# A change to a kernel

A Trainium2 kernel in raw Bass. Each change is traced through the code before it is run; then its result is given, and at the end why.

## The inputs

From the reference program:

~~~python
D_MODEL = 2048
BATCH = 1
SEQ = 512
DEPTH = 1
CHUNK = 64
Q_BLOCK = 128
D_MIX = D_MODEL
FOX_WIDTH = D_MIX // 2
GLA_WIDTH = D_MIX - FOX_WIDTH
FOX_HEAD_DIM = 128
FOX_HEADS = FOX_WIDTH // FOX_HEAD_DIM
GLA_HEADS = 4
GLA_DV = GLA_WIDTH // GLA_HEADS
GLA_DK = GLA_DV // 2
GLA_KEY_WIDTH = GLA_HEADS * GLA_DK
GLA_GATE_RANK = 16
GLA_GATE_TEMP = 16.0
D_FF = 4 * D_MODEL
N_MOD = 6
EPS = 1e-6
IN_SIZES = (FOX_WIDTH, FOX_WIDTH, FOX_WIDTH, FOX_HEADS,
            GLA_KEY_WIDTH, GLA_KEY_WIDTH, GLA_WIDTH, GLA_GATE_RANK, GLA_WIDTH)
IN_OFFSETS = tuple(int(o) for o in np.cumsum(IN_SIZES)[:-1])
D_IN_PROJ = int(sum(IN_SIZES))
kernel_name = "hymba_fox_gla_sandwich_adaln_block"
_drawn_inputs = setup_inputs
def setup_inputs(seed: int = 0) -> dict:
    key = jax.random.key(seed)
    ks = jax.random.split(key, 20)
    nrm = lambda k, shape, s: jax.random.normal(k, shape, jnp.float32) * s
    gain = lambda k, shape: 1.0 + nrm(k, shape, 0.02)
    L = DEPTH
    return {
        "x": nrm(ks[0], (BATCH, SEQ, D_MODEL), 1.0),
        "c": nrm(ks[1], (BATCH, D_MODEL), 1.0),
        "w_ada": nrm(ks[2], (L, D_MODEL, N_MOD * D_MODEL), 0.5 * D_MODEL ** -0.5),
        "b_ada": nrm(ks[3], (L, N_MOD * D_MODEL), 0.02),
        "g_pre_mix": gain(ks[4], (L, D_MODEL)),
        "g_post_mix": gain(ks[5], (L, D_MODEL)),
        "w_in": nrm(ks[6], (L, D_MODEL, D_IN_PROJ), D_MODEL ** -0.5),
        "b_fgate": 2.0 + nrm(ks[7], (L, FOX_HEADS), 0.1),
        "w_gla_a2": nrm(ks[8], (L, GLA_GATE_RANK, GLA_KEY_WIDTH), GLA_GATE_RANK ** -0.5),
        "b_gla_a2": nrm(ks[9], (L, GLA_KEY_WIDTH), 0.02),
        "g_fox_out": gain(ks[10], (L, FOX_HEADS, FOX_HEAD_DIM)),
        "g_gla_out": gain(ks[11], (L, GLA_HEADS, GLA_DV)),
        "w_out": nrm(ks[12], (L, D_MIX, D_MODEL), D_MIX ** -0.5),
        "g_pre_mlp": gain(ks[13], (L, D_MODEL)),
        "g_post_mlp": gain(ks[14], (L, D_MODEL)),
        "w_mlp_in": nrm(ks[15], (L, D_MODEL, D_FF), D_MODEL ** -0.5),
        "w_mlp_out": nrm(ks[16], (L, D_FF, D_MODEL), D_FF ** -0.5),
    }
def setup_inputs(seed=0):
    import zlib
    import numpy as np
    out = dict(_drawn_inputs(seed))
    spreads = {}
    factors = {'g_pre_mix': 6.624,
     'g_post_mix': 21.421,
     'b_fgate': 6.149,
     'b_gla_a2': 8.0,
     'g_fox_out': 200.0,
     'g_gla_out': 70.855,
     'g_pre_mlp': 84.828,
     'g_post_mlp': 106.097}
    for name, (base, spread) in spreads.items():
        noise = np.random.default_rng([zlib.crc32(name.encode()), seed]).standard_normal(out[name].shape)
        drawn = base * np.exp(spread * noise) if base else spread * noise
        out[name] = __import__('jax').numpy.asarray(drawn.astype(out[name].dtype))
    for name, factor in factors.items():
        out[name] = (out[name] * factor).astype(out[name].dtype)
    return out
~~~

## The kernel

This version passes the check below. Parts that the changes do not touch are left out, as marked.

~~~python
from contextlib import ExitStack
import numpy as np
import concourse.bass as bass
from concourse import mybir
F32 = mybir.dt.float32
F32R = mybir.dt.float32r
ALU = mybir.AluOpType
ACT = mybir.ActivationFunctionType
AX_X = mybir.AxisListType.X
P = 128
KIB = 1024
def build_block(nc, x, c, w_ada, b_ada, g_pre_mix, g_post_mix, w_in, b_fgate, w_gla_a2, b_gla_a2,
                g_fox_out, g_gla_out, w_out, g_pre_mlp, g_post_mlp, w_mlp_in, w_mlp_out, out):
    _, SEQ, D = x.shape
    KT = D // P
    TB = SEQ // P
    FOX_HEADS, FOX_DIM = g_fox_out.shape[1:]
    GLA_HEADS, GLA_DV = g_gla_out.shape[1:]
    RANK, GLA_KEYS = w_gla_a2.shape[1:]
    GLA_DK = GLA_KEYS // GLA_HEADS
    FOX_WIDTH = FOX_HEADS * FOX_DIM
    GLA_WIDTH = GLA_HEADS * GLA_DV
# ... lines 23 to 29 left out
    FF_COL = 3 * FOX_WIDTH
    GQ_COL = FF_COL + FOX_HEADS
    GK_COL = GQ_COL + GLA_KEYS
    GV_COL = GK_COL + GLA_KEYS
    GA_COL = GV_COL + GLA_WIDTH
    GR_COL = GA_COL + RANK
    TILES = 6
    FOX_GROUPS = FOX_HEADS // 2
    GROUPS = FOX_GROUPS + GLA_HEADS
    QA, QB, KA, KB, VA, VB = range(6)
# ... lines 40 to 52 left out
    SHIFT_M, SCALE_M, GATE_M, SHIFT_F, SCALE_F, GATE_F = [n * D for n in range(6)]
    Q_FOX = KT
# ... lines 55 to 59 left out
    w_in_t = w_in[0].rearrange("(k p) n -> p k n", p=P)
# ... lines 61 to 63 left out
    with ExitStack() as ctx:
        base = 16512
        R_A = base
        R_B = R_A + 64 * KIB
        R_C = R_B + 32 * KIB
        R_G = R_C + 48 * KIB
        R_T = R_G + 12 * KIB
        R_AD = R_G + 32 * KIB
# ... lines 72 to 96 left out
        grp = at("grp", [P, TILES, SEQ], R_G)
        y = at("y", [P, TB, D], R_G)
        am_item = [at(f"am_item{s}", [P, 2, 2, 512], (R_AD, R_AD + 8 * KIB, R_G, R_G + 8 * KIB)[s]) for s in range(4)]
        am_acc = [at(f"am_acc{s}", [P, 2, 512], (R_T + 12 * KIB, R_GG + 4 * KIB)[s]) for s in range(2)]
        rows_a = at("rows_a", [6 * KT, P], R_G + 16 * KIB)
        rows_c = at("rows_c", [KT, P], R_B)
        rows_b = at("rows_b", [20, P], R_G + 16 * KIB + 512)
        wm_raw = at("wm_raw", [P, KT, 40], R_T + 8 * KIB)
        wm_hi = at("wm_hi", [P, KT, 40], R_GG, F32R)
        wm_lo = at("wm_lo", [P, KT, 40], R_G + 17 * KIB, F32R)
        f_z = at("f_z", [40, SEQ], R_T + 4 * KIB)
# ... lines 108 to 134 left out
        def small(name, shape):
            t = at(name, shape, k_at[0])
            size = 4
            for n in shape[1:]:
                size *= n
            k_at[0] += (size + 31) // 32 * 32
            return t
        ident = small("ident", [P, P])
# ... lines 143 to 145 left out
        cols_a = small("cols_a", [P, 6 * KT])
        cols_b = small("cols_b", [P, 20])
        mod_a = small("mod_a", [P, KT])
        mod_b = small("mod_b", [P, KT])
        c_act = small("c_act", [P, KT])
        ga_t = small("ga_t", [RANK, SEQ])
        a2h = small("a2h", [RANK, P])
        b_fg = small("b_fg", [40, 1])
        cumq = small("cumq", [P, TB, FOX_HEADS])
        neg_half = small("neg_half", [P, 16])
        ss = small("ss", [P, 16])
        ms = small("ms", [P, 16])
        rstd = small("rstd", [P, 16])
# ... lines 159 to 164 stand in the diff
        pair = [ctx.enter_context(nc.psum_tensor(f"pair{b}", [P, 2, 512], F32)) for b in range(4)]
        bank = [pair[b // 2][:, b % 2, :] for b in range(8)]
        BA, BB = bank[6], bank[7]
        cum_dram = nc.dram_tensor("cum_scratch", (FOX_HEADS, SEQ), F32, kind="Internal").ap()
        x1_dram = nc.dram_tensor("x1_scratch", (SEQ, D), F32, kind="Internal").ap()
        x1_t = x1_dram.rearrange("(t p) d -> p t d", p=P)
        hid_dram = nc.dram_tensor("hid_scratch", (FBS - 2, P, 14, 2 * HALF), F32, kind="Internal").ap()
        def sem(name):
            return ctx.enter_context(nc.semaphore(name))
        x_in = [sem(f"x_in{t}") for t in range(TB)]
        rows_in = sem("rows_in")
        c_in = sem("c_in")
        bfg_in = sem("bfg_in")
        wm_in = sem("wm_in")
        w_in_s = [sem("w_in0"), sem("w_in1")]
        ada_in = [sem(f"ada_in{u}") for u in range(2)]
        am_in = [sem(f"am_in{s}") for s in range(4)]
# ... lines 182 to 193 left out
        ev_act = sem("ev_act")
        ev_dve = sem("ev_dve")
        consts = sem("consts")
        rows_tr = sem("rows_tr")
        c_tr = sem("c_tr")
        cols_ready = sem("cols_ready")
        ce_ready = sem("ce_ready")
        c_ready = sem("c_ready")
# ... lines 202 to 207 left out
        wm_zero = sem("wm_zero")
# ... lines 209 to 211 left out
        fz_abs = sem("fz_abs")
        fz_ln = sem("fz_ln")
        cum_ready = sem("cum_ready")
# ... lines 215 to 220 stand in the diff
        ada_acc = [sem("ada_acc0"), sem("ada_acc1")]
        ada_sum = sem("ada_sum")
        ada_col = sem("ada_col")
# ... lines 224 to 226 left out
        fox_v_tr = sem("fox_v_tr")
        fox_v_tok = sem("fox_v_tok")
        fox_qk = sem("fox_qk")
        fox_bias_ready = sem("fox_bias_ready")
        fox_max = sem("fox_max")
# ... lines 232 to 296 left out
        def arrived_group(r, mm):
            return 16 * GROUP_DMAS * (r * (MM_G // 2) + mm // 2 + 1)
        def arrived_out(cg, mm):
# ... lines 300 to 305 stand in the diff
        unit_at = [(q, dc, q) for q in range(UNITS // 2 - 2) for dc in range(2)]
        unit_at += [(6, 0, 6), (7, 0, 7), (7, 1, 7), (6, 1, 8)]
        PAIR_OF = [0, 1, 2, 3, 4, 5, 6, 7, 6]
# ... lines 309 to 311 left out
        HID_SLOT = (0, 6, 2, 4, 5, 3, 1)
# ... lines 313 to 360 left out
        block = ctx.enter_context(nc.Block())
        @block.sync
        def _(sp):
# ... lines 364 to 366 left out
            def load_fox(r, mm, wait=True):
                if wait:
                    slot_free(r * MM_G + mm)
                dst = group_view(w_raw[mm % 2])
                for k in range(2):
                    src = w_in_t[:, 2 * mm + k, 0:3 * FOX_WIDTH].rearrange("p (s n) -> p s n", s=3)
# ... lines 373 to 376 left out
            def load_gla(h, mm):
                slot_free((FOX_GROUPS + h) * MM_G + mm)
                dst = group_view(w_raw[mm % 2])
                k = slice(2 * mm, 2 * mm + 2)
                for t, col, width in ((GQ, GQ_COL, GLA_DK), (GK, GK_COL, GLA_DK), (GV0, GV_COL, GLA_DV),
                                      (GR0, GR_COL, GLA_DV)):
                    sp.dma_start(dst[:, :, t * P:t * P + width],
                                 w_in_t[:, k, bass.ds(h * width + col, width)]).then_inc(w_in_s[mm % 2], 16)
# ... lines 385 to 398 left out
            def load_m2(u, role):
                dst = v_raw[raw_at[u][role]]
                f_half, d_half = ((0, 0), (1, 0), (1, 1), (0, 1))[role]
                col = d_half * (D // 2) + unit_at[u][1] * 512
# ... lines 403 to 406 left out
            def load_hidden(o):
                q = hid_at[o]
                for h, block in enumerate(blocks_of(PAIR_OF[o // 7])):
                    src = hid_dram[block].rearrange("p (l s) n -> p l s n", l=2)[:, :, HID_SLOT[o % 7], :]
                    sp.dma_start(hid_part(hid_r[h], q).bitcast(F32), src).then_inc(hop_in[q], 16)
# ... lines 412 to 415 left out
            def load_ada(summed, col_a, col_b):
                for u, col in enumerate((col_a, col_b)):
                    sp.wait_ge(ada_acc[u], summed)
                    sp.dma_start(ada0[u][:, :, :], w_ada_t[:, :, bass.ds(col, P)]).then_inc(ada_in[u], 16)
            def load_mod_f(q, k):
                load_ada(q, k * P + SCALE_F, k * P + SHIFT_F)
            def load_gate(q, k, col, g_post):
                load_ada(q, k * 2 * P + col, k * 2 * P + col + P)
                sp.wait_ge(ada_col, q)
                sp.dma_start(bg_bc[:, 0, :], b_ada[0:1, bass.ds(k * 2 * P + col, 2 * P)].to_broadcast([P, 2 * P]))\
# ... lines 426 to 436 stand in the diff
                    sp.dma_start(am_item[n % 4][:, :, part, :], w_ada_t[:, k, col + cols:col + cols + 512])\
# ... lines 438 to 468 stand in the diff
                if n >= 13 and n % 4 == 1:
                    load_fox(0, (n - 5) // 4)
            load_fox(0, MM_G - 1)
            def load_cumb(f):
                sp.wait_ge(ev_act, 3 * f + 1)
# ... lines 474 to 477 left out
            with sp.Fori(1, FOX_GROUPS) as r:
# ... lines 479 to 493 left out
            with sp.Fori(0, GLA_HEADS - 1) as h:
                for mm in range(MM_G):
                    load_gla(h + 1, mm)
                    if mm == 0:
                        sp.wait_ge(ev_act, 3 * (FOX_GROUPS + h) + 1)
# ... lines 499 to 541 left out
            for u in range(UNITS):
                n = 7 * u
                group = unit_at[u][2]
                first = u == 0 or unit_at[u - 1][2] != group
# ... lines 546 to 578 left out
            for half in range(2):
                sp.wait_ge(o_ready, TB + half)
                sp.dma_start(out_t[:, 1, half * D // 2:(half + 1) * D // 2], v_raw[raw_at[UNITS][ROLE_OF_T[1]]][:, half, :])\
                    .then_inc(out_done, 16)
            sp.wait_ge(out_done, 16 * (TB + 1))
        @block.tensor
        def _(pe):
            def split_mm(dst, a, b, start, stop, onto=False):
                pe.matmul(dst, a[0], b[0], start=start, stop=False, skip_group_check=onto)
                pe.matmul(dst, a[0], b[1], start=False, stop=False, skip_group_check=onto)
                return pe.matmul(dst, a[1], b[0], start=False, stop=stop, skip_group_check=onto)
            def group_steps(r, first, slot, misc_step=None):
                for k in range(KT):
                    s, m = (k // 2) % 2, r * MM_G + k // 2
                    hi, lo = group_view(w_hi[s])[:, k % 2, :], group_view(w_lo[s])[:, k % 2, :]
                    if first:
                        slot(2 * k)
                    if k % 2 == 0:
                        pe.wait_ge(hi_done, m + 1)
                        pe.wait_ge(lo_done, m + 1)
                    if first:
                        pe.wait_ge(mod_lo, k + 1)
                        misc_step(k)
                    for b in range(TILES):
                        if k == 0 and not first:
                            pe.wait_ge((ev_act, ev_dve)[b % 2], r * 3 - 2 + b // 2)
                        cols = slice(b * P, b * P + P)
                        last = split_mm(bank[b][:, :], (hi[:, cols], lo[:, cols]),
                                        (in_hi[:, k, :], in_lo[:, k, :]), k == 0, k == KT - 1)
                        if k == KT - 1 and b < TILES - 1:
                            last.then_inc(tile_sum, 1)
                        if b == TILES - 1 and k % 2:
                            last.then_inc(w_used, 1)
                        if not first and b == 2:
                            slot(2 * k)
                    if not first:
                        slot(2 * k + 1)
            def ada_columns(q, dst):
                pe.wait_ge(ada_acc[0], q + 1)
                pe.wait_ge(ada_acc[1], q + 1)
                pe.matmul(dst[:, 0:1], acc[:, 0:P], ones[:, 0:1], start=True, stop=True)
                pe.matmul(dst[:, 1:2], acc[:, P:2 * P], ones[:, 0:1], start=True, stop=True).then_inc(ada_sum, 1)
            def ada_rows(q, dst):
                pe.wait_ge(ada_acc[0], q + 1)
                pe.wait_ge(ada_acc[1], q + 1)
                pe.matmul(dst[:, 0:2 * P], ones[:, :], acc[:, :], start=True, stop=True).then_inc(ada_sum, 1)
            def fox_slot(s, f):
                if s == 0:
                    pe.wait_ge(ev_act, 3 * f + 3)
                    pe.wait_ge(ev_dve, 3 * f + 3)
                    for t in range(TB):
                        last = pe.transpose(BB[:, t * P:t * P + P], grp[:, VA, t * P:t * P + P], ident[:, :])
                    last.then_inc(fox_v_tr, 1)
                if s == 1:
                    pe.wait_ge(fox_max, 8 * f + 1)
                    for t in range(TB):
                        last = pe.transpose(BA[:, t * P:t * P + P], grp[:, VB, t * P:t * P + P], ident[:, :])
                    last.then_inc(fox_v_tr, 1)
                if s % 3 == 0 and s // 3 < 8:
                    j = s // 3
                    i = j % TB
                    if j:
                        pe.wait_ge(fox_max, 8 * f + j)
                    if j == 1:
                        pe.wait_ge(fox_v_tok, 2 * f + 2)
                    if j == 0:
                        pe.wait_ge(ada_col, 3 * f + Q_FOX)
                    q_tile, k_tile = (QA, KA) if j < TB else (QB, KB)
                    pe.matmul(BA[:, 0:(i + 1) * P], grp[:, q_tile, i * P:i * P + P], grp[:, k_tile, 0:(i + 1) * P],
                              start=True, stop=True).then_inc(fox_qk, 1)
                if s % 3 == 2 and s // 3 < 8:
                    j = s // 3
                    pe.wait_ge(fox_exp, 8 * f + j + 1)
                    if j == 0:
                        pe.wait_ge(fox_v_tok, 2 * f + 1)
                    else:
                        pe.wait_ge(fox_out, 9 * f + j)
                    for t in range(j % TB + 1):
                        last = pe.transpose(BB[:, t * P:t * P + P], prob[:, t * P:t * P + P], ident[:, :])
                    last.then_inc(fox_p_tr, 1)
                if s % 3 == 1 and 4 <= s <= 25:
# ... lines 660 to 662 left out
                    if j == 0:
                        pe.wait_ge(fox_v_tok, 2 * f + 2)
# ... lines 665 to 676 left out
            def gla_slot(s, h, ada, last_head=False):
                if s == 0:
                    pe.wait_ge(ev_act, 3 * (h + FOX_GROUPS) + 3)
                    pe.wait_ge(ev_dve, 3 * (h + FOX_GROUPS) + 3)
                    pe.wait_ge(a2_in, 16 * (h + 1))
                    pe.wait_ge(fox_out, 9 * FOX_GROUPS)
                    pe.wait_ge(fox_max, 8 * FOX_GROUPS)
                    pe.wait_ge(ada_col, ada)
                    pe.matmul(BA[:, :], a2h[:, :], ga_t[:, :], start=True, stop=True).then_inc(gla_z, 1)
# ... lines 686 to 699 left out
                if s in (10, 13):
                    if s == 10:
                        pe.wait_ge(gla_k_tok, h + 1)
                    else:
                        pe.wait_ge(ada_col, ada + 1)
# ... lines 705 to 722 left out
                if s in (23, 24):
                    if s == 23:
                        pe.wait_ge(gla_norm, h + 1)
                        if not last_head:
                            pe.wait_ge(ada_col, ada + 2)
                    half = s - 23
                    for t in range(TB):
                        last = pe.transpose((BA, BB)[half][:, t * P:t * P + P],
                                            g_o[:, t, half * P:half * P + P], ident[:, :])
                    last.then_inc(gla_o_tr, 1)
                if s == 30 and not last_head:
                    pe.wait_ge(gla_cat, 2 * h + 1)
                    ada_rows(ada + 2, BA)
            pe.wait_ge(consts, 1)
            pe.wait_ge(c_in, 16)
            pe.transpose(BB[:, 0:KT], rows_c[:, :], ident[0:KT, 0:KT]).then_inc(c_tr, 1)
# ... lines 739 to 744 stand in the diff
                if k >= TILES:
                    pe.wait_ge((xt_act, xt_dve)[k % 2], (k - TILES) // 2 + 1)
# ... lines 747 to 766 stand in the diff
            def misc_step(k):
                if k == 0:
                    pe.wait_ge(wm_hid, 1)
                    pe.wait_ge(wm_lod, 1)
                last = split_mm(BB[0:40, :], (wm_hi[:, k, :], wm_lo[:, k, :]), (in_hi[:, k, :], in_lo[:, k, :]),
# ... lines 772 to 774 left out
            group_steps(0, True, start_slot, misc_step)
            FOX_ADA = {14: 0, 23: 1, 31: 2}
            def fox_ada_slot(s, f):
                if s in FOX_ADA:
                    j = min(s // 3, 7)
                    pe.wait_ge(fox_max, 8 * f + j + 1)
                    ada_columns(3 * f + (FOX_ADA[s] + Q_FOX), BA)
            def fox_slots(f):
                def slot(s):
                    if s - 1 in FOX_ADA:
                        pe.wait_ge(ada_col, 3 * f + (FOX_ADA[s - 1] + Q_FOX + 1))
# ... lines 786 to 798 stand in the diff
                group_steps(h + (FOX_GROUPS + 1), False, lambda s: gla_slot(s, h, h * 3 + Q_GLA))
            def out_steps(cg):
                steps = [(k, t) for k in range(KT) for t in range(TB)]
                if cg == CG - 1:
                    steps = steps[:KT * TB // 2] + [(k, t) for t in range(TB) for k in range(KT // 2, KT)]
                for k, t in steps:
# ... lines 805 to 811 left out
                    if k == 0:
                        if cg == 0:
                            pe.wait_ge((ev_act, ev_dve)[t % 2], GROUPS * 3 - 2 + t // 2)
                        elif cg == 1:
                            pe.wait_ge(ev_act, GROUPS * 3)
                            pe.wait_ge(ev_dve, GROUPS * 3)
                            pe.wait_ge(gla_cat, 2 * GLA_HEADS)
                        else:
                            pe.wait_ge(y_mul, (cg - 2) * TB + t + 1)
                            if t == TB - 1:
                                pe.wait_ge(ada_col, Q_GF - 3 + cg)
# ... lines 823 to 879 left out
            for i, (n, h) in enumerate(halves):
                u, p = n // 7, n % 7
                _, dc, group = unit_at[u]
                first = u == 0 or unit_at[u - 1][2] != group
# ... lines 884 to 889 left out
                if u and first and h == 0:
                    done, count = hid_arrived(o)
# ... lines 892 to 921 left out
        def _(act):
# ... lines 923 to 951 left out
            def fox_slot(s, f):
# ... lines 953 to 962 left out
                if s % 3 == 1 and s // 3 < 8:
                    j = s // 3
                    n = (j % TB + 1) * P
                    act.wait_ge(fox_max, 8 * f + j + 1)
# ... lines 967 to 972 left out
                if s % 3 == 0 and 3 <= s <= 24:
# ... lines 974 to 978 left out
                    act.activation(prob_t[:, 0:n], BB[:, 0:n], ACT.Copy).then_inc(fox_p_tok, 1)
            def fox_bias(f, j):
                i, head = j % TB, 2 * f + j // TB
                if j:
                    act.wait_ge(fox_max, 8 * f + j)
                act.activation(bias[:, 0:(i + 1) * P], cumb[j // TB][:, 0:(i + 1) * P], ACT.Identity,
                               scale=-1.0, bias=cumq[:, i, bass.ds(head, 1)]).then_inc(fox_bias_ready, 1)
            def gla_slot(s, h):
                if s == 2:
                    act.wait_ge(gla_abs, h + 1)
                    act.activation(g_e[:, :], g_e[:, :], ACT.Exp)
                    act.drain()
                    act.activation(g_e[:, :], g_e[:, :], ACT.Ln, bias=1.0).then_inc(gla_ln, 1)
                if s in (2, 4):
                    half = s // 2 - 1
                    act.wait_ge(gla_v_tr, 2 * h + s // 2)
                    act.activation(gv_tok[:, :, half * P:half * P + P],
                                   BB[:, :].rearrange("p (t d) -> p t d", t=TB), ACT.Copy).then_inc(gla_v_tok, 1)
                if s == 5:
# ... lines 998 to 1001 left out
                    act.activation(sig, grp[:, GR0:GR1 + 1, :], ACT.Exp, scale=-1.0).then_inc(gla_sig_e, 1)
                if s == 8:
                    act.wait_ge(gla_k_tr, h + 1)
                    act.activation(kd_tok[:, :, :], BA[:, :].rearrange("p (t d) -> p t d", t=TB), ACT.Copy)\
                        .then_inc(gla_k_tok, 1)
                if s in (17, 18):
                    n = s - 17
                    act.wait_ge(gla_o, 2 * h + n + 1)
# ... lines 1010 to 1015 stand in the diff
            for t in range(TB):
                act.wait_ge(x_in[t], 16)
# ... lines 1018 to 1023 stand in the diff
            act.wait_ge(x_tr, KT)
            act.wait_ge(xt_dve, KT // 2)
            def first_hi(m):
                act.wait_ge(w_in_s[m], arrived_group(0, m))
                act.activation(w_hi[m][:, NARROW], w_raw[m][:, NARROW], ACT.Copy).then_inc(hi_done, 1)
            def modulate(k):
                act.wait_ge(am_col, k // 4 + 1)
                act.activation(in_tmp[:, k, :], xn_t[:, k, :], ACT.Identity, scale=mod_a[:, k:k + 1],
                               bias=mod_b[:, k:k + 1]).then_inc(mod_tmp, 1)
                act.wait_ge(mod_tmp, k + 1)
                act.activation(in_hi[:, k, :], in_tmp[:, k, :], ACT.Copy).then_inc(mod_hi, 1)
            act.wait_ge(wm_in, 32)
            act.activation(wm_hi[:, :, :], wm_raw[:, :, :], ACT.Copy).then_inc(wm_hid, 1)
# ... lines 1037 to 1046 left out
            act.drain()
            act.activation(f_a[32:40, :], f_a[32:40, :], ACT.Ln, bias=1.0).then_inc(fz_ln, 1)
            split_hi(MM_G, arrived_group(1, 0), 0, NARROW)
            evict_group(0, True)
# ... lines 1051 to 1057 stand in the diff
                if k < 12:
                    act.wait_ge(w_used, (GROUPS - 1) * MM_G + k // 2 + 1)
                    if k == 0:
                        act.wait_ge(fox_out, 9 * FOX_GROUPS)
                    if k >= FOX_HEADS:
                        act.wait_ge(gla_cat, k + 1 - FOX_HEADS)
                act.activation(in_hi[:, k, :], cat[:, k, :], ACT.Copy).then_inc(cat_hi, 1)
# ... lines 1065 to 1174 left out
            def hid_tile(hf, t):
                first = 6 + 2 * (t // 2)
# ... lines 1177 to 1192 left out
            def raw_ready(u, p):
                if p in (P1, P3, P2):
                    done, count = raw_arrived(u, {P1: B11, P3: B22, P2: B21}[p])
# ... lines 1196 to 1211 left out
            def square_out(k):
                t, cg, done, count = SQUARES[k]
# ... lines 1214 to 1216 left out
                part = (y_t2, y_t1)[t // 2][:, t % 2, cg, :]
# ... lines 1218 to 1221 left out
            SQUARES = []
# ... lines 1223 to 1227 left out
            t, cg, done, count = SQUARES[-1]
# ... lines 1229 to 1252 left out
        def _(dve):
# ... lines 1254 to 1289 left out
            def gate_row(q, k, src, k0=0):
                dve.wait_ge(bg_in, 32 * (k + k0 + 1))
                dve.wait_ge(ada_sum, q + 1)
                part = gg[:, bass.ds(k * 2 * P, 2 * P)]
# ... lines 1294 to 1343 left out
            def gla_slot(s, h, ada, last_head=False):
# ... lines 1345 to 1388 left out
                if s == 18:
                    dve.wait_ge(gla_o_tok, 2 * h + 2)
                    for t in range(TB):
                        last = dve.tensor_tensor_reduce(g_junk[:, :], g_o[:, t, :], g_o[:, t, :], 1.0 / GLA_DV, EPS,
                                                        ALU.mult, ALU.add, ms[:, t:t + 1])
                        if t < TB - 1:
                            dve.drain()
# ... lines 1396 to 1403 left out
                if s in (24, 25):
                    half = s - 24
                    dve.drain()
# ... lines 1407 to 1414 left out
            dve.drain()
            dve.reciprocal(c_act[:, :], c_act[:, :])
            dve.drain()
            dve.tensor_tensor(c_act[:, :], c_act[:, :], BB[:, 0:KT], ALU.mult).then_inc(c_ready, 1)
            dve.drain()
            def add_am(n):
                block, i = n // 8, n % 8
                total = am_acc[block % 2][:, :, :]
                dve.wait_ge(am_in[n % 4], 32 * (n // 4 + 1))
                if i == 0 and block >= 2:
                    dve.wait_ge(am_sum, block - 1)
                for kk in range(2):
                    k = 2 * i + kk
                    item, c_k = am_item[n % 4][:, kk, :, :], c_act[:, k:k + 1]
                    if k:
                        dve.drain()
                        last = dve.scalar_tensor_tensor(total, item, c_k, total, ALU.mult, ALU.add)
# ... lines 1432 to 1439 stand in the diff
            dve.drain()
# ... lines 1441 to 1454 stand in the diff
            def modulated_lo(k, n):
                dve.wait_ge(mod_hi, n + 1)
                dve.tensor_tensor(in_lo[:, k, :], in_tmp[:, k, :], in_hi[:, k, :].bitcast(F32),
# ... lines 1458 to 1461 left out
                                  ALU.subtract).then_inc(lo_done, 1)
            def mod_columns_m(block):
                k = slice(4 * block, 4 * block + 4)
# ... lines 1465 to 1475 stand in the diff
            dve.tensor_tensor(wm_lo[:, :, :], wm_raw[:, :, :], wm_hi[:, :, :].bitcast(F32), ALU.subtract)\
                .then_inc(wm_lod, 1)
            first_lo(0)
            for k in range(KT):
                modulated_lo(k, k)
                if k == 1:
                    first_lo(1)
# ... lines 1483 to 1493 stand in the diff
            dve.sem_inc(ada_col, KT)
            dve.wait_ge(misc_sum, 1)
            dve.wait_ge(bfg_in, 16)
            dve.tensor_scalar(f_z[32:40, :], BB[32:40, :], b_fg[32:40, 0:1], None, ALU.add)
            dve.tensor_copy(ga_t[:, :], BB[0:RANK, :])
            dve.drain()
            dve.scalar_tensor_tensor(f_a[32:40, :], f_z[32:40, :], -1.0, f_z[32:40, :], ALU.mult, ALU.min)\
                .then_inc(fz_abs, 1)
            dve.wait_ge(fz_ln, 1)
            dve.scalar_tensor_tensor(f_a[32:40, :], f_z[32:40, :], 0.0, f_a[32:40, :], ALU.min, ALU.subtract)
            dve.drain()
            dve.wait_ge(consts, 2)
            dve.tensor_tensor_scan(f_z[32:40, :], ones[32:40, 0:1].to_broadcast([8, SEQ]), f_a[32:40, :], 0.0,
                                   ALU.mult, ALU.add).then_inc(cum_ready, 1)
# ... lines 1508 to 1630 left out
            def b12_sums(u, third):
                q = raw_at[u]
                if third:
                    done, count = raw_arrived(u, B22)
# ... lines 1635 to 1638 left out
                else:
                    done, count = raw_arrived(u, B12)
# ... lines 1641 to 1644 left out
            def add_product(n):
                u, p = n // 7, n % 7
                c11, c12, c21, c22 = quarters(unit_at[u][1])
                src = pair[psum_of(u, p)]
# ... lines 1649 to 1653 left out
                def add(dst, first):
# ... lines 1655 to 1727 left out
            for t in range(2):
                dve.wait_ge(o_sq, 15 + t)
                total(t)
                part = y_t2[:, t, 1, :]
# ... lines 1732 to 1738 left out
        def _(pool):
# ... lines 1740 to 1805 left out
            def b22_sums(u):
                q = raw_at[u]
                pool.wait_ge(t_dve, 2 * u + 1)
                done, count = raw_arrived(u, B22)
# ... lines 1810 to 1856 left out
~~~

## The check

Each version is built for the chip and then run in the instruction-level simulator with its race detector on. The run must end, and the outputs must be finite and agree with the reference within bounds. A version can fail by a data race, a semaphore race, a deadlock, NaN or inf, wrong values, a read of memory that it has not written, or a refusal by the build. The simulator fills memory that was never written with NaN and refuses most reads of bytes that still belong to an earlier tile.

## Change 1, to the kernel above

~~~diff
--- before.py
+++ after.py
@@ -159,6 +159,7 @@
         ss4 = small("ss4", [P, 4])
         ss_x = small("ss_x", [P, 8])
         decay = small("decay", [P, NCH])
+        am_tot = small("am_tot", [P, 8])
         assert k_at[0] <= nc.sbuf_usable_end
         C_GPRE, C_SHM, C_SCM, C_SHF, C_SCF, C_GPRE2 = [KT * n for n in range(6)]
         B_A2, B_GFOX, B_GGLA = 0, GLA_HEADS, GLA_HEADS + FOX_HEADS
@@ -215,6 +216,7 @@
         cumq_tr = sem("cumq_tr")
         cumq_ready = sem("cumq_ready")
         am_used = sem("am_used")
+        am_mul = sem("am_mul")
         am_sum = sem("am_sum")
         am_col = sem("am_col")
         ada_mul = [sem("ada_mul_act"), sem("ada_mul_pool")]
@@ -300,6 +302,13 @@
             return RAW_OUT + 16 * (cg * (MM_O // 2) + mm // 2 + 1)
         def arrived_mlp(b, mm):
             return RAW_MLP + 16 * (b * (MM_O // 2) + mm // 2 + 1)
+        AM_PE = [(1, 3, 5, 7)] + [(1, 3, 5)] * 3
+        def on_pe(n):
+            return n % 8 in AM_PE[n // 8]
+        def items_before(n, pe):
+            return sum(on_pe(i) == pe for i in range(n))
+        AM_COL = 192
+        CUMQ = 384
         LAST = FBS - 1
         X, W, Y, Q = range(4)
         UNITS = FBS
@@ -426,11 +435,12 @@
                     .then_inc(bg_in, 16)
                 sp.dma_start(bg_bc[:, 1, :], g_post[0:1, bass.ds(k * 2 * P, 2 * P)].to_broadcast([P, 2 * P]))\
                     .then_inc(bg_in, 16)
-            def as_rows(dst, src, done):
-                sp.dma_start(dst, src.rearrange("o (k p) -> (o k) p", p=P)).then_inc(done, 16)
             def load_am(n):
                 if n >= 4:
-                    sp.wait_ge(am_used, n - 3)
+                    if on_pe(n - 4):
+                        sp.wait_ge(am_mul, items_before(n - 3, True))
+                    else:
+                        sp.wait_ge(am_used, items_before(n - 3, False))
                 cols = 512 * (n // 8)
                 k = slice(2 * (n % 8), 2 * (n % 8) + 2)
                 for part, col in enumerate((SCALE_M, SHIFT_M)):
@@ -438,31 +448,18 @@
                         .then_inc(am_in[n % 4], 16)
             def load_x(t):
                 sp.dma_start(x_raw[:, t, :], x_t[:, t, :]).then_inc(x_in[t], 16)
-            as_rows(rows_c[:, :], c[0:1, :], c_in)
+            sp.dma_start(rows_c[:, :], c[0:1, :].rearrange("o (k p) -> (o k) p", p=P)).then_inc(c_in, 16)
             load_am(0)
             load_x(0)
             load_x(1)
             load_am(1)
             load_x(2)
             load_x(3)
-            load_am(2)
-            load_am(3)
-            for n, src in enumerate((g_pre_mix[0:1, :], b_ada[0:1, SHIFT_M:SHIFT_M + D],
-                                     b_ada[0:1, SCALE_M:SCALE_M + D], b_ada[0:1, SHIFT_F:SHIFT_F + D],
-                                     b_ada[0:1, SCALE_F:SCALE_F + D], g_pre_mlp[0:1, :])):
-                as_rows(rows_a[n * KT:(n + 1) * KT, :], src, rows_in)
-            as_rows(rows_b[B_A2:B_GFOX, :], b_gla_a2, rows_in)
-            sp.dma_start(rows_b[B_GFOX:B_GGLA, :], g_fox_out[0]).then_inc(rows_in, 16)
-            sp.dma_start(rows_b[B_GGLA:20, :], g_gla_out[0].rearrange("h (k p) -> (h k) p", p=P)).then_inc(rows_in, 16)
-            load_am(4)
-            sp.wait_ge(wm_zero, 1)
-            sp.dma_start(wm_raw[:, :, 0:RANK], w_in_t[:, :, GA_COL:GA_COL + RANK]).then_inc(wm_in, 16)
-            sp.dma_start(wm_raw[:, :, 32:32 + FOX_HEADS], w_in_t[:, :, FF_COL:FF_COL + FOX_HEADS]).then_inc(wm_in, 16)
-            sp.dma_start(b_fg[32:40, :], b_fgate.rearrange("o h -> h o")).then_inc(bfg_in, 16)
-            load_am(5)
+            for n in range(2, 5):
+                load_am(n)
             load_fox(0, 0, wait=False)
-            load_am(6)
-            load_am(7)
+            for n in range(5, 8):
+                load_am(n)
             load_fox(0, 1, wait=False)
             for n in range(8, 32):
                 load_am(n)
@@ -739,6 +736,19 @@
             pe.wait_ge(rows_in, 16 * 9)
             pe.transpose(BA[:, 0:6 * KT], rows_a[:, :], ident[0:6 * KT, 0:6 * KT])
             pe.transpose(BA[:, 128:148], rows_b[:, :], ident[0:20, 0:20]).then_inc(rows_tr, 1)
+            pe.wait_ge(c_ready, 1)
+            def am_columns(n):
+                col = AM_COL + 8 * (1 + AM_PE[n // 8].index(n % 8))
+                pe.wait_ge(am_in[n % 4], 32 * (n // 4 + 1))
+                for part in range(2):
+                    for j in range(4):
+                        for kk in range(2):
+                            k = 2 * (n % 8) + kk
+                            last = pe.matmul(BA[:, col + 4 * part + j:col + 4 * part + j + 1],
+                                             am_item[n % 4][:, kk, part, j * P:j * P + P], c_act[:, k:k + 1],
+                                             start=kk == 0, stop=kk == 1)
+                last.then_inc(am_mul, 1)
+            am_columns(1)
             for k in range(KT):
                 if k == 0:
                     pe.wait_ge(xn_ready, TB)
@@ -747,20 +757,25 @@
                 for t in range(TB):
                     last = pe.transpose(bank[k % TILES][:, t * P:t * P + P], x_raw[:, t, k * P:k * P + P], ident[:, :])
                 last.then_inc(x_tr, 1)
+            for n in AM_PE[0][1:]:
+                am_columns(n)
             def start_slot(s):
                 if s == 0:
                     pe.wait_ge(xt_act, KT // 2)
                     pe.wait_ge(xt_dve, KT // 2)
                     pe.wait_ge(cols_ready, 1)
-                    pe.wait_ge(c_ready, 1)
+                if s % 8 and s // 8 < 3:
+                    if s % 8 == 2:
+                        pe.wait_ge(am_col, s // 8 + 1)
+                    am_columns(8 * (s // 8 + 1) + AM_PE[s // 8 + 1][s % 8 // 2 - 1])
                 if s % 8 == 0:
                     block = s // 8
-                    pe.wait_ge(am_used, 8 * (block + 1))
+                    pe.wait_ge(am_used, items_before(8 * (block + 1), False))
                     if block:
                         pe.wait_ge(am_col, block)
                     for part in range(2):
                         for j in range(4):
-                            last = pe.matmul(BA[:, 4 * part + j:4 * part + j + 1],
+                            last = pe.matmul(BA[:, AM_COL + 4 * part + j:AM_COL + 4 * part + j + 1],
                                              am_acc[block % 2][:, part, j * P:j * P + P], ones[:, 0:1],
                                              start=True, stop=True)
                     last.then_inc(am_sum, 1)
@@ -786,13 +801,18 @@
                     fox_slot(s, f)
                     fox_ada_slot(s, f)
                 return slot
-            pe.wait_ge(cum_ready, 1)
-            for t in range(TB):
-                last = pe.transpose(BA[:, t * FOX_HEADS:(t + 1) * FOX_HEADS], f_z[32:40, t * P:t * P + P],
-                                    ident[32:40, 32:40])
-            last.then_inc(cumq_tr, 1)
-            pe.wait_ge(cumq_ready, 1)
-            with pe.Fori(1, FOX_GROUPS) as r:
+            def first_fox_slot(s):
+                if s == 0:
+                    pe.wait_ge(cum_ready, 1)
+                    for t in range(TB):
+                        last = pe.transpose(BA[:, CUMQ + t * FOX_HEADS:CUMQ + (t + 1) * FOX_HEADS],
+                                            f_z[32:40, t * P:t * P + P], ident[32:40, 32:40])
+                    last.then_inc(cumq_tr, 1)
+                if s == 1:
+                    pe.wait_ge(cumq_ready, 1)
+                fox_slots(0)(s)
+            group_steps(1, False, first_fox_slot)
+            with pe.Fori(2, FOX_GROUPS) as r:
                 group_steps(r, False, fox_slots(r - 1))
             group_steps(FOX_GROUPS, False, fox_slots(FOX_GROUPS - 1))
             with pe.Fori(0, GLA_HEADS - 1) as h:
@@ -1010,6 +1030,15 @@
                     act.activation(g_o[:, 2 * n:2 * n + 2, :],
                                    (BA, BB)[n][:, :].rearrange("p (t d) -> p t d", t=2), ACT.Copy,
                                    scale=GLA_DK ** -0.5).then_inc(gla_o_tok, 1)
+            def as_rows(dst, src):
+                act.dma_start(dst, src.rearrange("o (k p) -> (o k) p", p=P)).then_inc(rows_in, 16)
+            for n, src in enumerate((g_pre_mix[0:1, :], b_ada[0:1, SHIFT_M:SHIFT_M + D],
+                                     b_ada[0:1, SCALE_M:SCALE_M + D], b_ada[0:1, SHIFT_F:SHIFT_F + D],
+                                     b_ada[0:1, SCALE_F:SCALE_F + D], g_pre_mlp[0:1, :])):
+                as_rows(rows_a[n * KT:(n + 1) * KT, :], src)
+            as_rows(rows_b[B_A2:B_GFOX, :], b_gla_a2)
+            act.dma_start(rows_b[B_GFOX:B_GGLA, :], g_fox_out[0]).then_inc(rows_in, 16)
+            act.dma_start(rows_b[B_GGLA:20, :], g_gla_out[0].rearrange("h (k p) -> (h k) p", p=P)).then_inc(rows_in, 16)
             act.wait_ge(c_tr, 1)
             act.activation(c_act[:, :], BB[:, 0:KT], ACT.Exp, scale=-1.0).then_inc(ce_ready, 1)
             act.wait_ge(c_ready, 1)
@@ -1018,6 +1047,10 @@
                 if t:
                     act.drain()
                 act.activation(x_junk[:, :], x_raw[:, t, :], ACT.Square, accum_out=ss[:, t:t + 1]).then_inc(x_ss, 1)
+            act.wait_ge(wm_zero, 1)
+            act.dma_start(wm_raw[:, :, 0:RANK], w_in_t[:, :, GA_COL:GA_COL + RANK]).then_inc(wm_in, 16)
+            act.dma_start(wm_raw[:, :, 32:32 + FOX_HEADS], w_in_t[:, :, FF_COL:FF_COL + FOX_HEADS]).then_inc(wm_in, 16)
+            act.dma_start(b_fg[32:40, :], b_fgate.rearrange("o h -> h o")).then_inc(bfg_in, 16)
             for k in range(0, KT, 2):
                 act.wait_ge(x_tr, k + 1)
                 act.activation(xn_t[:, k, :], bank[k % TILES][:, :], ACT.Copy).then_inc(xt_act, 1)
@@ -1051,7 +1084,7 @@
             act.wait_ge(cum_ready, 1)
             act.dma_start(cum_dram, f_z[32:40, :]).then_inc(cum_out, 16)
             act.wait_ge(cumq_tr, 1)
-            act.activation(cumq[:, :, :], BA[:, 0:TB * FOX_HEADS].rearrange("p (t h) -> p t h", t=TB), ACT.Copy)\
+            act.activation(cumq[:, :, :], BA[:, CUMQ:CUMQ + TB * FOX_HEADS].rearrange("p (t h) -> p t h", t=TB), ACT.Copy)\
                 .then_inc(cumq_ready, 1)
             act.wait_ge(cumq_ready, 1)
             def cat_half(k):
@@ -1432,8 +1465,7 @@
                     else:
                         last = dve.tensor_scalar(total, item, c_k, None, ALU.mult)
                 last.then_inc(am_used, 1)
-            for n in range(2):
-                add_am(n)
+            add_am(0)
             dve.wait_ge(rows_tr, 1)
             dve.tensor_copy(cols_a[:, :], BA[:, 0:6 * KT])
             dve.tensor_copy(cols_b[:, :], BA[:, 128:148])
@@ -1441,14 +1473,11 @@
             for col in (C_SCM, C_SCF):
                 last = dve.tensor_scalar(cols_a[:, col:col + KT], cols_a[:, col:col + KT], 1.0, None, ALU.add)
             last.then_inc(cols_ready, 1)
-            for n in range(2, 4):
-                add_am(n)
             for t in range(TB):
                 dve.wait_ge(x_rstd, t + 1)
                 dve.tensor_scalar(x_raw[:, t, :], x_raw[:, t, :], rstd[:, t:t + 1], None, ALU.mult)\
                     .then_inc(xn_ready, 1)
-            for n in range(4, 6):
-                add_am(n)
+            add_am(2)
             for k in range(1, KT, 2):
                 dve.wait_ge(x_tr, k + 1)
                 dve.tensor_copy(xn_t[:, k, :], bank[k % TILES][:, :]).then_inc(xt_dve, 1)
@@ -1465,11 +1494,15 @@
                 def col(first):
                     return cols_a[:, first + 4 * block:first + 4 * block + 4]
                 dve.wait_ge(am_sum, block + 1)
-                dve.tensor_tensor(mod_b[:, k], BA[:, 4:8], col(C_SHM), ALU.add)
-                dve.tensor_tensor(mod_a[:, k], BA[:, 0:4], col(C_SCM), ALU.add)
+                dve.wait_ge(am_mul, items_before(8 * (block + 1), True))
+                parts = BA[:, AM_COL:AM_COL + 8 * (1 + len(AM_PE[block]))].rearrange("p (s c) -> p c s", c=8)
+                dve.tensor_reduce(am_tot[:, :], parts, AX_X, ALU.add)
+                dve.drain()
+                dve.tensor_tensor(mod_b[:, k], am_tot[:, 4:8], col(C_SHM), ALU.add)
+                dve.tensor_tensor(mod_a[:, k], am_tot[:, 0:4], col(C_SCM), ALU.add)
                 dve.drain()
                 dve.tensor_tensor(mod_a[:, k], mod_a[:, k], col(C_GPRE), ALU.mult).then_inc(am_col, 1)
-            for n in range(6, 8):
+            for n in (4, 6):
                 add_am(n)
             mod_columns_m(0)
             dve.wait_ge(wm_hid, 1)
@@ -1483,11 +1516,11 @@
                 if k % 2 and 3 <= k < KT - 1:
                     split_lo((k + 1) // 2, (k + 1) // 2 % 2, NARROW)
                 if k < 12:
-                    for n in range(8 + 2 * k, 10 + 2 * k):
-                        add_am(n)
+                    for i in ((), (0,), (2, 4), (6, 7))[k % 4]:
+                        add_am(8 * (k // 4 + 1) + i)
                 if k % 4 == 3 and k < KT - 1:
                     mod_columns_m(k // 4 + 1)
-            dve.wait_ge(am_used, 32)
+            dve.wait_ge(am_used, items_before(32, False))
             dve.sem_inc(ada_acc[0], KT)
             dve.sem_inc(ada_acc[1], KT)
             dve.sem_inc(ada_sum, KT)
~~~

### Trace

1. Hunks in order.
- `am_tot`, [P, 8] fp32, 32 bytes per partition.
- Semaphore `am_mul`.
- `AM_PE`, `on_pe`, `items_before`, `AM_COL = 192`, `CUMQ = 384`.
- SP: `load_am` waits on `am_mul` or `am_used`; the row, `wm_raw` and `b_fg` loads leave SP.
- PE: wait on `c_ready`, `am_columns(1)` before the x transposes, items 3, 5, 7 after them.
- PE `start_slot`: items of blocks 1 to 3; accumulator sums move to BA columns 192 to 199.
- PE: the `cumq` transposes move into slot 0 of group 1, BA column 384; the loop starts at 2.
- ACT issues the row, `wm_raw` and `b_fg` loads and reads `cumq` from column 384.
- DVE: fewer `add_am` calls; `mod_columns_m` reduces BA parts into `am_tot`; the final count changes.

2. Item division. Block 0 gives PE 1, 3, 5, 7 and DVE 0, 2, 4, 6. Blocks 1 to 3 give PE offsets 1, 3, 5 and DVE 0, 2, 4, 6, 7. DVE issues 0; 2; 4, 6; then at k=1 item 8, k=2 items 10 and 12, k=3 items 14 and 15, and likewise at k=5 to 7 and 9 to 11. Totals are 19 and 13, and 19 + 13 = 32. Each block's first item is on DVE, so `tensor_scalar` still initialises the accumulator.

3. Can a load overwrite an item still in use? `load_am(5)` replaces item 1 and waits `am_mul >= 1`. `load_am(19)` replaces item 15 and waits `am_used >= 9`: DVE items 0, 2, 4, 6, 8, 10, 12, 14, 15. `load_am(31)` replaces 27 and waits for 12 PE items: 1, 3, 5, 7, 9, 11, 13, 17, 19, 21, 25, 27. Both engines consume in ascending order, so each count names the right item. Arrival is `32 * (n // 4 + 1)`, with one item in flight per slot semaphore. This closes.

4. Does the arithmetic agree? A PE item contracts 128 rows for kk=0 with `start=True`, then kk=1 accumulates in the same column. The next column's `start=True` clears bits but leaves data, as the Trainium skill's PSUM page states, and no other BA group is open then. Item 7 uses column 192 + 32 = 224, up to 231. The reduction for block 0 reads 192 to 231; later blocks read 192 to 223. View `p (s c) -> p c s` reduces s to [P, 8]; scale is 0:4 and shift 4:8. A drain separates the reduction from its readers. DVE has one PSUM input, and every column read was written. Values agree.

5. Could the new consumers deadlock? Start: PE item 1 needs only `c_ready` and load 1, neither behind PE work that follows. Load 6 needs DVE item 2, after `xn_ready`; load 7 needs PE item 3, after the transposes. At s=0, PE needs `am_used >= 4`, supplied by 0, 2, 4, 6. Middle: at s=2 it needs `am_col >= 1`, produced from that sum. DVE at k=3 needs fox chunk 2, issued after load 13, which needs PE item 9 at s=2; that precedes PE's wait for `mod_lo` of k=1. At s=8 PE needs `am_used >= 9`, reached with item 15. Its load needs item 11 from s=4.

6. Last trip: fox chunk 6 follows load 29, needing item 25 at s=18. Loads 30 and 31 need DVE item 26 at k=10 and PE item 27 at s=20. The sum at s=24 needs `am_used >= 19`, completed before `mod_columns_m(3)` waits. No cycle appears. That column step also waits for all 13 `am_mul`, so the later `ada_acc` increments release the weight buffers after both engines' reads.

7. Moved DMAs. ACT makes nine increments of 16, and PE still waits `16 * 9`. `wm_in` receives 32 and `bfg_in` 16. The `wm_zero` increment line is left out. `c_in` stays on SP, so the c transpose does not depend on the moved rows. Nothing printed fails here.

8. Is `am_columns(1)` safe beside the row copies? PE transposes rows into BA, increments `rows_tr`, waits for `c_ready` and `am_in[1] >= 32`, then writes BA columns 200 to 207. DVE increments `c_ready` before `add_am(0)`, and only afterwards runs `dve.wait_ge(rows_tr, 1)` and `dve.tensor_copy(cols_a[:, :], BA[:, 0:6 * KT])`, followed by columns 128 to 147. No wait in PE before item 1 covers these reads: `xn_ready` comes after the item, and `cols_ready` is waited on only in `start_slot(0)`.

9. The bytes are disjoint, but BA is one bank, `bank[6]`, and both accesses cover all four quadrants. The Trainium skill's PSUM page says that a TensorE write and a VectorE read in one bank and quadrant at the same time collide even at disjoint columns, and that guarding must go by bank and quadrant. Loads 0 and 1 are separated on SP by x tiles 0 and 1, which makes PE likely late, but DMA issue order orders nothing between PE and DVE. The pair is unordered.

10. Do the other `am_columns` calls share this? Items 3, 5, 7 follow `xn_ready >= TB`, which DVE produces after the row copies. At s=2, 10 and 18, `am_col` orders the preceding column reads. At s=8, 16 and 24, `am_col >= block` does the same. These close; item 1 is the exception.

11. The `cumq` move: slot 0 writes BA 384 to 415 and increments `cumq_tr`, releasing ACT's read. The same slot continues with `fox_slots(0)(0)`: transposes of VA into BB, then the j=0 matmul into BA columns 0 to 127. `cumq_ready` is waited on only at s=1. The `ev_act >= 3` wait concerns evictions that ACT issues before its `cumq` read, and `ada_col >= KT` comes from DVE. So ACT's BA read and PE's BA write are unordered too, again in disjoint columns of one bank. Four transposes stand between them and make overlap in time less likely, without ordering them.

12. Does delaying the transposes block group 1? Its k=0 matmuls for b=0 to 2 wait on evictions of group 0, which ACT issues before `cumq_tr`. DVE's `cum_ready` follows `misc_sum` and `fz_ln`. Static group 1 plus loop trips 2 and 3 plus the final static group preserve all four group calls. No new cycle is visible.

13. Weighing: counts, columns, coverage and liveness hold. The remaining faults are two same-bank pairs, met first at `am_columns(1)` against the `cols_a` and `cols_b` copies, then at `cumq`. Neither has overlapping bytes or a certain overlap in time, so a check by bytes or actual timing could accept them. Since no semaphore orders either bank pair, the forecast is a PSUM bank race at the first pair, with considerable doubt.

Verdict before the run: it fails with a data race (chance of passing: 46 in 100).

### Result

The version failed with a data race.

~~~text
PsumBankConflict: PSUM bank conflict (core 0): DVE READ(pair3) and the earlier PE WRITE(pair3) both use PSUM bank 6, partitions 0-31, and nothing orders them: the earlier instruction is PE instruction #13 and engine DVE is only synchronized with PE instructions through #3.
Prior Instruction I-1724 :  PE Matmult out=[dt.float32@pair3_set+204:[[1024, 128], [1, 1]]] in=[dt.float32@c_act_133_set+3:[[16, 128], [1, 1]], dt.float32@am_item1_83_set+1536:[[2048, 128], [1, 128]]] start_tensor_calc=False stop_tensor_calc=True tile_size=(128, 128) tile_position=(0, 0) 
Current Instruction I-14456 : DVE TensorCopy wait:S[rows_tr]>=1 out=[dt.float32@cols_a_129_set:[[96, 128], [1, 96]]] in=[dt.float32@pair3_set:[[1024, 128], [1, 96]]] 
~~~

## Trying a fix

Step 8 found this fault: PE instruction #13, the `kk=1` matmul of item 1 into `pair3` column 204, against the DVE copy into `cols_a`, ordered only through PE #3, the `rows_b` transpose. `cols_ready` supplies the missing order. Step 11's `cumq` pair needs its wait in slot 0 too.

~~~diff
--- before.py
+++ after.py
@@ -749,4 +749,5 @@
                                              start=kk == 0, stop=kk == 1)
                 last.then_inc(am_mul, 1)
+            pe.wait_ge(cols_ready, 1)
             am_columns(1)
             for k in range(KT):
@@ -809,5 +810,4 @@
                                             f_z[32:40, t * P:t * P + P], ident[32:40, 32:40])
                     last.then_inc(cumq_tr, 1)
-                if s == 1:
                     pe.wait_ge(cumq_ready, 1)
                 fox_slots(0)(s)
~~~

`cols_ready` follows both BA copies and a printed drain, and after `c_ready`, which PE has already waited for, DVE reaches it with item 0 and `rows_tr` only, so PE cannot deadlock there. Waiting for `cumq_ready` in slot 0 puts ACT's read before the j=0 matmul; ACT needs only group 0 and `cumq_tr`. No count changes. The risk is a hidden fault in left-out lines, such as reuse of `f_z` bytes now that its transposes come later. That weighs less than the two closed pairs. Chance of passing: 83 in 100.

The patched version passed the check.

The run confirms that the patched version passes the check; it was not run on a chip. The added `cols_ready` wait cures the reported fault; the moved `cumq_ready` wait orders the second pair. It gives up item 1 running on PE beside the row copies, and VA transposes beside ACT's `cumq` read; a wait just before the j=0 matmul would keep the latter. No run tested the `cumq` hunk alone. "ACT needs only group 0 and `cumq_tr`" is false: ACT also has `act.wait_ge(cum_ready, 1)` and `arrived_group(1, 0)`.

## Why change 1 failed

The deciding rule is in the Trainium skill's PSUM page: two engines on one bank and quadrant must be ordered, even at disjoint columns. Before the change, PE's next printed BA write after the row transposes came behind `pe.wait_ge(cols_ready, 1)` in slot 0, and PE waited for `cumq_ready` before group 1 began. By that page a chip would be harmed if the accesses met in time: `PSUM_COLLISION` and mostly wrong read data. Whether they meet was not run.

The trace in hindsight. The forecast was right. Steps 8 and 9 decided it, naming the pair that the message prints. One clause of step 12 is false: of the k=0 matmuls, b=1 waits on `ev_dve`, so that eviction is not one that ACT issues; the verdict does not rest on it. The result settles step 13's doubt that "a check by bytes or actual timing could accept them": the checker goes by bank and missing order. The second pair, in step 11, is not in the message, and no run reports it; it rests on the printed code, and the patched version orders it. Step 7 left `wm_zero` open on a left-out line.

To carry over. When matmuls move ahead of a wait and write unused columns of a shared PSUM bank, check that every other engine's access to that bank and quadrant is ordered with them by a semaphore; disjoint columns do not help.
